# A change to a kernel

A Trainium2 kernel in Tile. Each change is traced through the code before it is run; then its result is given, and at the end why.

## The inputs

From the reference program:

~~~python
D_MODEL = 1024
BATCH = 1
SEQ = 256
DEPTH = 2
N_META = 16
EPS = 1e-6
GATE_CLAMP = 1.0 - 1e-6
CONV_DIM = D_MODEL // 2
CONV_K = 31
MLA_HEADS = D_MODEL // 128
Q_RANK = D_MODEL // 4
KV_RANK = D_MODEL // 8
NOPE_DIM = 64
ROPE_DIM = 32
V_DIM = 64
QK_DIM = NOPE_DIM + ROPE_DIM
ROPE_BASE = 10000.0
Q_BLOCK = 128
HGRN_HEADS = D_MODEL // 256
HGRN_DK = 128
HGRN_DV = (D_MODEL // 2) // HGRN_HEADS
HGRN_CHUNK = 64
D_FF = 4 * D_MODEL
N_BRANCH = 3
SPLIT_SIZES = (
    2 * CONV_DIM,
    Q_RANK,
    KV_RANK,
    ROPE_DIM,
    HGRN_HEADS * HGRN_DK,
    HGRN_HEADS * HGRN_DK,
    HGRN_HEADS * HGRN_DV,
    HGRN_HEADS * HGRN_DV,
    N_BRANCH * D_MODEL,
)
SPLIT_POINTS = tuple(int(s) for s in np.cumsum(SPLIT_SIZES)[:-1])
N_IN = int(sum(SPLIT_SIZES))
DEEPNORM_ALPHA = (2.0 * DEPTH) ** 0.25
DEEPNORM_BETA = (8.0 * DEPTH) ** -0.25
LN_EPS = 1e-5
N_ATTN_HEADS = 8
REL_BUCKETS = 32
REL_MAX_DIST = 2048
A_HEADS = 8
A_HEAD_DIM = D_MODEL // 16
A_BLOCK = 128
def setup_inputs(seed=0):
    out = dict(first_inputs(seed))
    for name, value in second_inputs(seed + 1).items():
        if name != "x":
            out[name + "_2"] = value
    return out
def setup_inputs(seed=0):
    import zlib
    import numpy as np
    out = dict(_drawn_inputs(seed))
    spreads = {}
    factors = {'conv_ln_b': 4.386,
     'q_a_norm_g': 3.512,
     'q_norm_g': 3.492,
     'k_norm_g': 3.84,
     'rel_bias_2': 4.632,
     'ab_conv_2': 2.825,
     'ab_head_norm_2': 34.105,
     'c_gate_b_2': 8.0,
     'c_cmp_pos_2': 4.663,
     'moe_br_g_2': 7.07,
     'moe_br_e_2': 26.068}
    for name, (base, spread) in spreads.items():
        noise = np.random.default_rng([zlib.crc32(name.encode()), seed]).standard_normal(out[name].shape)
        drawn = base * np.exp(spread * noise) if base else spread * noise
        out[name] = jnp.asarray(drawn.astype(out[name].dtype))
    for name, factor in factors.items():
        out[name] = (out[name] * factor).astype(out[name].dtype)
    return out
~~~

## The kernel

This version passes the check below. Parts that the changes do not touch are left out, as marked.

~~~python
import itertools
import math
from contextlib import ExitStack
import numpy as np
import concourse.bass as bass
import concourse.tile as tile
from concourse import mybir
F32 = mybir.dt.float32
F32R = mybir.dt.float32r
I32 = mybir.dt.int32
U32 = mybir.dt.uint32
AF = mybir.ActivationFunctionType
ALU = mybir.AluOpType
AX = mybir.AxisListType
PSUM = bass.MemoryType.PSUM
P = 128
D = 1024
L = 272
S = 256
NEG = -1e30
LAG = 2
SC = 1
RATE = 4
GU = 2
CAP = 128
CLAMP = float(np.float32(1.0 - 1e-6))
ALPHA = math.sqrt(2.0)
def _bucket(dist):
    n = np.maximum(dist, 0)
    nf = np.maximum(n, 1).astype(np.float32)
    large = 16 + (np.log(nf / np.float32(16)) / np.float32(math.log(2048 / 16)) * np.float32(16)).astype(np.int32)
    return np.where(n < 16, n, np.minimum(large, 31))
LEVELS = (128, 64, 32, 16, 8, 4, 2)
class Pack:
    def __init__(self):
        self.at, self.cols, self.n = {}, [], 0
    def add(self, name, a):
        a = np.asarray(a, np.float32)
        if a.shape[0] < P:
            a = np.concatenate([a, np.zeros((P - a.shape[0],) + a.shape[1:], np.float32)], 0)
        shape = a.shape[1:]
        a = a.reshape(P, -1)
        self.at[name] = (self.n, a.shape[1], shape)
        self.cols.append(a)
        self.n += a.shape[1]
    def array(self):
        return np.ascontiguousarray(np.concatenate(self.cols, 1))
def _constants():
# ... lines 49 to 55 left out
    c2.add("cos", np.tile(cos.T, (8, 1)))
    c2.add("sin", np.tile(sin.T, (8, 1)))
# ... lines 58 to 69 left out
        same = (i[:, None] // b) == (i[None, :] // b)
# ... lines 71 to 80 left out
    c3.add("rowa", np.tile(rowa, (8, 1)))
    c3.add("rowc", np.tile(rowc, (8, 1)))
    c1.add("uin", (i[:, None] <= i[None, :]).astype(np.float32))
    c1.add("pmask", np.where(i[:, None] > i[None, :], 1e30, 0.0))
    c1.add("iota", np.tile(np.where(i < CAP, i + 1, 1 << 20).astype(np.float32), (P, 1)))
    c1.add("iotap", np.where(i < CAP, i + 1, 1 << 20).astype(np.float32)[:, None])
    c1.add("four", np.tile(np.array([4, 3, 2, 1], np.float32), (P, 1)))
    return c1, c2, c3, c4
C1, C2, C3, C4 = _constants()
def _params(inp):
    p = Pack()
    def feat(a, n):
        a = np.asarray(a)
        return np.moveaxis(a.reshape(a.shape[:-1] + (n, P)), -1, 0)
    def head(a):
        return np.moveaxis(np.asarray(a), -1, 0)
# ... lines 97 to 105 left out
    p.add("qnr", np.tile(head(inp["q_norm_g"])[64:96], (4, 1)))
# ... lines 107 to 123 left out
def _param_layout():
    z = lambda *s: np.zeros(s, np.float32)
    return _params(dict(
        norm1_g=z(2, 1024), norm2_g=z(2, 1024), conv_w=z(2, 31, 512), conv_b=z(2, 512), conv_ln_g=z(2, 512),
        conv_ln_b=z(2, 512), q_a_norm_g=z(2, 256), kv_a_norm_g=z(2, 128), q_norm_g=z(2, 96), k_norm_g=z(2, 96),
        hgrn_lb_logits=z(2, 512), hgrn_norm_g=z(2, 512), ab_conv_2=z(1, 4, 1024), c_cmp_pos_2=z(1, 2, 32, 128),
        rel_bias_2=z(32, 8), ab_w_in_2=z(1, 1024, 3592), ab_gate_b_2=z(1, 8), c_w_in_2=z(1, 1024, 2584),
        c_gate_b_2=z(1, 24), ln_g_2=z(2, 2, 1024), ln_b_2=z(2, 2, 1024), moe_br_g_2=z(2, 4), moe_br_e_2=z(2, 4, 4),
        moe_wr_g_2=z(2, 1024, 4), moe_wr_e_2=z(2, 4, 1024, 4)))
PL = _param_layout()
MODE = {"pool_alloc_mode": "stack"}
class K:
    def __init__(self, ctx, tc, I, out, dbg):
        self.ctx, self.tc, self.nc, self.I, self.out, self.dbg = ctx, tc, tc.nc, I, out, dbg
        self.n = 0
    def uid(self, s):
        self.n += 1
        return f"{s}_{self.n}"
    def pool(self, name, ctx=None, bufs=1, space=None, side=None):
        kw = {} if space is None else {"space": space}
        if side is not None:
            kw["side"] = side
        return (ctx or self.ctx).enter_context(self.tc.tile_pool(name=self.uid(name), bufs=bufs, **kw))
    def t(self, pool, shape, tag, dt=F32, bufs=None):
        kw = {} if bufs is None else {"bufs": bufs}
        return pool.tile(shape, dt, tag=tag, name=self.uid(tag), **kw)
    def dump(self, name, ap):
        if name in self.dbg:
            self.nc.sync.dma_start(self.dbg[name], ap)
    def split(self, hi, lo, src, scale=None):
        nc = self.nc
        if scale is None:
            nc.scalar.copy(hi, src)
            nc.vector.tensor_tensor(out=lo, in0=src, in1=hi.bitcast(F32), op=ALU.subtract)
        else:
            nc.scalar.activation(hi, src, AF.Copy, scale=scale)
            nc.vector.scalar_tensor_tensor(
                out=lo, in0=src, scalar=scale, in1=hi.bitcast(F32), op0=ALU.mult, op1=ALU.subtract)
    def raw(self, w, k0, kt, c0, ncol, pool=None):
        raw = self.t(pool or self.W, [P, 2048], "raw")
        rv = raw[:, : kt * ncol].rearrange("p (k c) -> p k c", k=kt)
        self.nc.sync.dma_start(rv, w[k0 * P : (k0 + kt) * P, c0 : c0 + ncol].rearrange("(k p) c -> p k c", p=P))
        return rv
    def weights(self, w, k0, kt, c0, ncol, rv=None):
        if rv is None:
            rv = self.raw(w, k0, kt, c0, ncol)
        parts = []
        h = kt // 2 if kt > 1 else kt
        for j in range(0, kt, h):
            hi = self.t(self.W, [P, 1024], "whi", F32R)[:, : h * ncol].rearrange("p (k c) -> p k c", k=h)
            lo = self.t(self.W, [P, 1024], "wlo", F32R)[:, : h * ncol].rearrange("p (k c) -> p k c", k=h)
            self.split(hi, lo, rv[:, j : j + h])
            parts += [(hi[:, i], lo[:, i]) for i in range(h)]
        return parts
    def mm3(self, ps, a, b, first, last):
        mm = self.nc.tensor.matmul
        mm(ps, a[0], b[0], start=first, stop=False)
        mm(ps, a[0], b[1], start=False, stop=False)
        mm(ps, a[1], b[0], start=False, stop=last)
    @staticmethod
    def run(steps):
        for _ in steps:
            pass
    def weave(self, mains, fill, per=1):
        for _ in self.rounds(mains):
            for _ in range(per):
                next(fill, None)
    @staticmethod
    def rounds(mains):
        mains, active, more = iter(mains), [], True
        while more or active:
            new = next(mains, None)
            if new is None:
                more = False
            else:
                active.append(new)
            active = [m for m in active if next(m, K) is not K]
            yield
    def lin_ws(self, *a):
        self.run(self.lin_ws_steps(*a))
    def lin_xs(self, *a):
        self.run(self.lin_xs_steps(*a))
# ... lines 206 to 232 left out
    def lin_xs_steps(self, w, KT, c0, ncol, x, toks, evac, aux=False):
        kc = 2048 // ncol
        ch = []
        for k0 in range(0, KT, kc):
            ch += self.weights(w, k0, min(kc, KT - k0), c0, ncol)
        for i, (t0, n) in enumerate(toks):
            ps = (self.t(self.PA, [P, 512], "aux") if aux else self.t(self.PM, [P, 512], "mm"))[:n, :ncol]
            for k in range(KT):
                a = tuple(part[:, t0 : t0 + n] for part in x(k))
                self.mm3(ps, a, ch[k], k == 0, k == KT - 1)
            evac(i, ps)
            yield
    def rsqrt(self, pool, src, n, scale, eps, shape=None):
# ... lines 246 to 249 left out
        nc.vector.tensor_scalar(out=v, in0=src, scalar1=scale, scalar2=eps, op0=ALU.mult, op1=ALU.add)
        nc.vector.tensor_scalar(out=y.bitcast(I32), in0=v.bitcast(I32), scalar1=-0.5, scalar2=1597463007.0,
                                op0=ALU.mult, op1=ALU.add)
        for _ in range(3):
# ... lines 254 to 257 left out
    def starts(self, N):
        return (0, 128, 144) if N == L else (0, 128)
    def sums(self, ps, col, N, parts):
        for j, t0 in enumerate(self.starts(N)):
            for i, (ap, one) in enumerate(parts):
                self.nc.tensor.matmul(ps[:, col(j) : col(j) + 1], ap[:, t0 : t0 + P], one, start=i == 0,
                                      stop=i == len(parts) - 1)
    def spread(self, ps, r, col, N, m):
        for j, t0 in enumerate(self.starts(N)):
            lhsT = r[:, col(j) : col(j) + 1].to_broadcast([P, m])
            if t0 == 144:
                self.nc.tensor.matmul(ps[:m, 256:272], lhsT, self.ident[:, 112:128], start=True, stop=True)
            else:
                self.nc.tensor.matmul(ps[:m, t0 : t0 + P], lhsT, self.ident, start=True, stop=True)
    def rms_feat(self, pool, x, KT, g, dst, N, sq):
        st = self.t(self.PA, [P, 512], "aux")
        self.sums(st, lambda j: j, N, [(sq[:, k], self.ones[:, 0:1]) for k in range(KT)])
        self.apply_rms(pool, x, KT, g, dst, N, self.rms_spread(pool, st, KT, N))
    def rms_spread(self, pool, st, KT, N):
        n = len(self.starts(N))
        rs = self.rsqrt(pool, st[:, :n], n, 1.0 / (KT * P), 1e-6)
        rb = self.t(self.PA, [P, 512], "aux")
        self.spread(rb, rs, lambda j: j, N, P)
        return rb
    def apply_rms(self, pool, x, KT, g, dst, N, rb):
        nc = self.nc
        for k in range(KT):
            tmp = self.tmp(pool)[:, :N]
            nc.vector.scalar_tensor_tensor(out=tmp, in0=x[:, k], scalar=g[:, k : k + 1], in1=rb[:, :N],
                                           op0=ALU.mult, op1=ALU.mult)
            hi, lo = dst(k)
            self.split(hi, lo, tmp)
    def add_squares(self, pool, i, o, N):
        if i == 0:
            self.sqs = self.t(self.PA, [P, 512], "aux")
        sq = self.tmp(pool)[:, :N]
        self.nc.scalar.activation(sq, self.xT[:, i, o:], AF.Square)
        starts = self.starts(N)
        for j, t0 in enumerate(starts):
            self.nc.tensor.matmul(self.sqs[:, j : j + 1], sq[:, t0 : t0 + P], self.ones[:, 0:1], start=i + j == 0,
                                  stop=i == 7 and j == len(starts) - 1)
    def pack(self, pool, dram, lay, name):
        a = self.t(pool, [P, lay.n], name)
        self.nc.sync.dma_start(a, dram)
        def get(key, at=None):
            o, n, shape = lay.at[key]
            v = a[:, o : o + n]
            if len(shape) > 1:
                names = " ".join(f"a{i}" for i in range(len(shape)))
                v = v.rearrange(f"p ({names}) -> p {names}", **{f"a{i}": s for i, s in enumerate(shape)})
            return v
        return get
    def start(self):
        nc = self.nc
        self.PP = self.pool("persist")
        self.W = self.pool("weights", bufs=3)
        self.PM = self.pool("psmm", bufs=4, space=PSUM)
        self.PA = self.pool("psaux", bufs=4, space=PSUM)
        self.c1 = self.pack(self.PP, self.I["c1"], C1, "c1")
        self.ident = self.c1("ident")
        self.ones = self.t(self.PP, [P, P], "ones")
        nc.gpsimd.memset(self.ones, 1.0)
        self.ones512 = self.t(self.PP, [P, P], "ones512")
        nc.gpsimd.memset(self.ones512, 1.0 / 512)
    def first_block(self):
        nc = self.nc
        with ExitStack() as c:
# ... lines 325 to 327 left out
            self.xl = self.t(self.XP, [P, 8, L], "xl", F32R)
            self.lv = self.t(self.XP, [P, 8, P], "lvm", mybir.dt.uint8)
            self.read_input()
            self.c2 = self.pack(self.XP, self.I["c2"], C2, "c2")
# ... lines 332 to 335 left out
    def read_input(self):
        nc = self.nc
        with ExitStack() as c:
            ip = self.pool("inp", c)
            self.tb = 4
            toks = self.t(ip, [P, 3, D], "toks")
            nc.sync.dma_start(toks[:16, 0], self.I["meta"])
            for a in range(2):
                nc.sync.dma_start(toks[:, 1 + a], self.I["x"][0][a * P : a * P + P])
            self.par = self.pack(self.PP, self.I["par"], PL, "par")
            sm = self.t(ip, [P, 3], "insm")
            nc.gpsimd.memset(sm, 1.0)
            junk = self.t(ip, [P, 2, D], "junk")
            nc.scalar.activation(junk[:16, 0], toks[:16, 0], AF.Square, accum_out=sm[:16, 0:1])
# ... lines 350 to 353 left out
            for k in range(8):
# ... lines 355 to 358 left out
                nc.tensor.transpose(ps[:, 144:272], toks[:, 2, ks], self.ident)
                nc.scalar.copy(self.xT[:, k], ps[:, :L])
            rb = self.t(self.PA, [P, 512], "aux")
            for j, (t0, n) in enumerate(((0, 16), (16, P), (144, P))):
# ... lines 363 to 368 left out
    def bounds(self):
        nc = self.nc
        p = self.par("lbl")
        T = lambda s: self.t(self.XP, [P, 4], s)
# ... lines 373 to 393 left out
    def u(self, bp, shape, dt=F32):
        n = int(np.prod(shape[1:]))
        v = self.t(bp, [P, 1088], "u", dt, bufs=self.ub)[: shape[0], :n]
        if len(shape) > 2:
            names = " ".join(f"a{i}" for i in range(len(shape) - 1))
            v = v.rearrange(f"p ({names}) -> p {names}", **{f"a{i}": k for i, k in enumerate(shape[1:])})
        return v
    def tmp(self, bp, dt=F32):
        return self.t(bp, [P, L], "tmp", dt, bufs=self.tb)
    def layer(self, l):
        nc, I = self.nc, self.I
        o = 0 if l == 0 else 16
        N = L - o
# ... lines 407 to 415 left out
            def gates(b):
                for half in range(2):
                    tg = tgs[b, half] = self.t(bp, [P, 4, L], "tg", bufs=4)[:, :, :N]
                    yield from self.lin_ws_steps(
                        w, 8, [(3488 + b * D + half * 512 + i * P, P) for i in range(4)], xo, N,
                        lambda i, ps: nc.scalar.activation(tg[:, i], ps, AF.Tanh, scale=0.5))
# ... lines 422 to 428 left out
                    def put(i, ps):
                        m = mix[half][:, i]
                        nc.vector.scalar_tensor_tensor(out=m if first else tg[:, i], in0=tg[:, i], scalar=1.0, in1=ps,
                                                       op0=ALU.add, op1=ALU.mult)
                        if not first:
                            nc.vector.tensor_tensor(out=m, in0=m, in1=tg[:, i], op=ALU.add)
# ... lines 435 to 457 left out
            def resid(i, ps):
                xi = self.xT[:, i, o:]
                nc.vector.tensor_tensor(out=xi, in0=xi, in1=ps, op=ALU.add)
                self.add_squares(bp, i, o, N)
                self.split(self.xh[:, i, o:], self.xl[:, i, o:], xi, self.par("n2")[:, l, i : i + 1])
# ... lines 463 to 477 left out
            def relu2(i, ps):
                r = self.t(fp, [P, N], "r", bufs=3)
                nc.scalar.activation(r, ps, AF.Relu)
                q = self.t(fp, [P, N], "q", bufs=3)
                nc.vector.tensor_tensor(out=q, in0=r, in1=r, op=ALU.mult)
                self.split(hh[:, i], hl[:, i], q)
            if l == 0:
                self.tables(fp)
            def last(i, ps):
                xi = self.xT[:, i, o:]
                t = self.tmp(fp)[:, :N]
                nc.vector.tensor_tensor(out=t, in0=ps, in1=r2, op=ALU.mult)
                nc.vector.tensor_tensor(out=xi, in0=xi, in1=t, op=ALU.add)
                if l == 0:
                    self.add_squares(fp, i, 0, L)
                else:
                    self.split(self.hh[:, i], self.hl[:, i], xi)
            self.lin_ws(I["w_ff1"][l], 8, [(i * P, P) for i in range(32)], xo, N, relu2)
            self.lin_ws(I["w_ff2"][l], 32, [(i * P, P) for i in range(8)], lambda k: (hh[:, k], hl[:, k]), N, last)
    def ysplit(self, bp):
        return (self.t(bp, [P, 4, L], "yh", F32R, bufs=2), self.t(bp, [P, 4, L], "yl", F32R, bufs=2))
    def conv(self, l, bp, w, x, ys):
        nc = self.nc
        pad = self.t(bp, [P, 4, L + 30], "pad")
        nc.gpsimd.memset(pad[:, :, 0:30], 0.0)
        gt = {}
        def evac(i, ps):
            j = i % 4
            if j < 2:
                gt[j] = self.tmp(bp)
                nc.scalar.activation(gt[j], ps, AF.Tanh, scale=0.5)
            else:
                nc.vector.scalar_tensor_tensor(out=pad[:, 2 * (i // 4) + j - 2, 30:], in0=gt[j - 2], scalar=1.0,
                                               in1=ps, op0=ALU.add, op1=ALU.mult)
# ... lines 512 to 552 left out
    def rope(self, bp, src, r):
        nc = self.nc
        cos, sin, rot = self.c2("cos"), self.c2("sin"), self.c2("rot")
        ps = self.t(self.PA, [P, 512], "aux")
        nc.tensor.matmul(ps[r, :L], rot[r, r], src[r], start=True, stop=True)
        t1 = self.tmp(bp)
        nc.vector.tensor_tensor(out=t1[r], in0=ps[r, :L], in1=sin[r], op=ALU.mult)
        nc.vector.tensor_tensor(out=src[r], in0=src[r], in1=cos[r], op=ALU.mult)
        nc.vector.tensor_tensor(out=src[r], in0=src[r], in1=t1[r], op=ALU.add)
    def mla(self, l, bp, w, x, ys):
        nc, I = self.nc, self.I
# ... lines 564 to 570 left out
        def evac(i, ps):
            if i < 3:
                nc.scalar.copy(cq[:, i], ps)
                nc.scalar.activation(csq[:, i], ps, AF.Square)
            else:
                nc.scalar.activation(ksr[s32], ps[s32], AF.Square)
                nc.vector.tensor_scalar_mul(kr[s32], ps[s32], kg[s32])
# ... lines 578 to 589 left out
        for half in range(2):
# ... lines 591 to 593 left out
            ch = self.weights(I["w_ukv"][l], 0, 1, 512 * half, 512)[0]
            nc.scalar.copy(kh[s32], kr[s32].unsqueeze(1).to_broadcast([32, 4, L]))
            for h in range(4):
                ps = self.t(self.PM, [P, 512], "mm")[:64, :L]
# ... lines 598 to 602 left out
            for i, (t0, n) in enumerate([(0, P), (P, P), (256, 16)]):
                ps = self.t(self.PM, [P, 512], "mm")[:n, :256]
                self.mm3(ps, tuple(q[:, t0 : t0 + n] for q in kvx), vw, True, True)
                nc.scalar.copy(v[:n, i], ps)
            st = self.t(self.PA, [P, 512], "aux")
            for j, t0 in enumerate(self.starts(L)):
# ... lines 609 to 617 left out
            raw = self.t(self.W, [P, 2048], "raw")[:, :768].rearrange("p (k h e) -> p k h e", k=2, h=4)
            nc.sync.dma_start(raw.rearrange("p k h e -> p k (h e)"),
                              I["w_uq"][l][:, 384 * half : 384 * half + 384].rearrange("(k p) c -> p k c", p=P))
            ch = [self.t(self.W, [P, 1024], t, F32R)[:, :768].rearrange("p (k c) -> p k c", k=2) for t in ("whi", "wlo")]
# ... lines 622 to 643 left out
            sv = self.t(bp, [P, 12], "qsm", bufs=2)
            nc.gpsimd.memset(sv, 1.0)
            nc.vector.tensor_copy(sv[:, 0:8], st[:, 0:8])
            nc.vector.tensor_copy(sv[:16, 8:12], st[:16, 8:12])
            rq = self.rsqrt(bp, sv, 12, 1.0, 96e-6)
            self.rope(bp, qr, slice(0, P))
            for h in range(4):
                nc.scalar.copy(qa[s32, h], qr[32 * h : 32 * h + 32])
                rb = self.t(self.PA, [P, 512], "aux")
                self.spread(rb, rk, lambda j: 4 * j + h, L, 96)
# ... lines 654 to 659 left out
    def mla_head(self, bp, q, k, v, h, rq, pair, half, y):
# ... lines 661 to 669 left out
        sm = self.t(bp, [P, 3], "msm", bufs=2)
        nc.gpsimd.memset(mx, 0.0)
        nc.gpsimd.memset(sm, 1.0)
        parts = ((128, ps[:, 0:128], s[:, 0:128], cm[:, 256:384]),
                 (128, ps[:, 128:384], s[:, 128:384], cm[:, 128:384]),
# ... lines 675 to 697 left out
        pT = pair[h] = self.t(bp, [P, 432], "mpT", bufs=2)
        nc.scalar.copy(pT[:, 0:416], pq[:, 0:416])
        nc.vector.tensor_copy(pT[:16, 416:432], pq[:16, 416:432])
        yield
# ... lines 702 to 712 left out
    def hgrn(self, l, bp, w, x, ys):
# ... lines 714 to 716 left out
        def values():
            t4 = self.u(bp, [P, 4, L])
            def vev(i, ps):
                t = self.tmp(bp)
                nc.scalar.activation(t, ps, AF.Tanh, scale=0.5)
                nc.vector.scalar_tensor_tensor(out=t4[:, i], in0=t, scalar=1.0, in1=ps, op0=ALU.add, op1=ALU.mult)
# ... lines 723 to 725 left out
            for i, (t0, n) in enumerate([(0, P), (P, P), (256, 16)]):
                ps = self.t(self.PA, [P, 512], "aux")
                for j in range(4):
                    nc.tensor.transpose(ps[:n, j * P : j * P + P], t4[:, j, t0 : t0 + n], self.ident)
                nc.scalar.copy(vm[:, i] if i < 2 else vt, ps[:n])
            st_["v"] = (vm[:, 0], vm[:, 1], vt)
            yield
        def cols(p):
# ... lines 734 to 737 left out
            def fev(i, ps):
                nc.scalar.activation(f[:, i], ps, AF.Tanh, scale=-0.5)
                nc.vector.tensor_scalar(out=k[:, i], in0=f[:, i], scalar1=1.0,
                                        scalar2=self.lbk[:, l, 2 * p + i : 2 * p + i + 1], op0=ALU.add, op1=ALU.mult)
                nc.vector.tensor_scalar(out=f[:, i], in0=k[:, i], scalar1=-CLAMP, scalar2=1.0, op0=ALU.max,
                                        op1=ALU.add)
            yield from self.lin_ws_steps(w, 8, [(1952 + (2 * p + i) * P, P) for i in range(2)], x, L, fev)
            yield from self.lin_ws_steps(w, 8, [(1440 + (2 * p + i) * P, P) for i in range(2)], x, L,
                                         lambda i, ps: nc.scalar.copy(q[:, i], ps))
            nc.vector.tensor_tensor(out=qx, in0=q, in1=f, op=ALU.mult)
            st_[p] = (q, k, f, qx)
        def gates():
            for p in range(2):
                gs = st_["g", p] = self.u(bp, [P, 2, L])
                def gev(i, ps):
                    t = self.tmp(bp)
                    nc.scalar.activation(t, ps, AF.Tanh, scale=0.5)
                    nc.vector.scalar_tensor_tensor(out=gs[:, i], in0=t, scalar=1.0, in1=ps, op0=ALU.add, op1=ALU.mult)
                yield from self.lin_ws_steps(w, 8, [(2976 + (2 * p + i) * P, P) for i in range(2)], x, L, gev)
        def chain(p):
# ... lines 758 to 760 left out
            att = self.t(bp, [16, 2, 16], "hatt", bufs=2)
            nc.gpsimd.memset(at, 0.0)
            nc.gpsimd.memset(att, 0.0)
            def tail(n, xq):
                ps = self.t(self.PA, [P, 512], "aux")
                for h in range(2):
                    nc.tensor.matmul(ps[:16, h * 16 : h * 16 + 16], k[:, h, 256:272], xq[:, h, 256:272], start=True,
                                     stop=True)
                m = lv[:16, n, :16].unsqueeze(1).to_broadcast([16, 2, 16])
                nc.vector.copy_predicated(out=att, mask=m, data=ps[:16, :32].rearrange("p (h t) -> p h t", h=2))
            def level(n):
                B = LEVELS[n]
# ... lines 773 to 775 left out
                for h in range(2):
                    for ch in range(2):
                        o, sl = (2 * h + ch) * 64, slice(ch * P, ch * P + P)
                        nc.tensor.matmul(ps[:rows, o : o + 64], k[:, h, ch * P : ch * P + rows],
                                         qx[:, h, sl].rearrange("p (n two t) -> p n two t", two=2, t=H)[:, :, 1],
                                         start=True, stop=True)
                pv = ps[:, :256].rearrange("p (h n t) -> p h n t", h=4, t=H)
                av = at.rearrange("p h (n two t) -> p h n two t", two=2, t=H)[:, :, :, 1]
                if n <= 2:
                    for j in range(nb):
                        r = slice(j * B, j * B + H)
                        nc.scalar.copy(av[r, :, j], pv[r, :, j])
                else:
                    m = lv[:, n].rearrange("p (n two t) -> p n two t", two=2, t=H)[:, :, 1]
                    nc.vector.copy_predicated(out=av, mask=m.unsqueeze(1).to_broadcast([P, 4, nb, H]), data=pv)
                if B <= 16:
                    tail(n, qx)
# ... lines 793 to 800 left out
            TT = nc.vector.tensor_tensor
            gt = self.t(bp, [P, 2, L], "hgt", bufs=2)
            o = 0
            for n in range(6, -1, -1):
                B = LEVELS[n]
                H = B // 2
                level(n)
                yield
                N = L if B <= 16 else 256
# ... lines 810 to 822 left out
            for i in range(2):
# ... lines 824 to 827 left out
                cr = self.t(bp, [P, 160], "hcr", bufs=2)
                nc.scalar.copy(cr, ps[:, :160])
                crs.append(cr)
            yield
# ... lines 832 to 860 left out
    def to_tokens(self, src, put):
        for a in range(2):
            for half in range(2):
                ps = self.t(self.PA, [P, 512], "aux")
                for k in range(4):
                    self.nc.tensor.transpose(ps[:, k * P : k * P + P], src(4 * half + k)[:, a * P : a * P + P],
                                             self.ident)
                put(a, half, ps)
    def residual(self, a, half, ps):
        self.nc.scalar.activation(self.r[:, a, half * 512 : half * 512 + 512], ps, AF.Copy, scale=ALPHA)
    def second_block(self):
        nc, I = self.nc, self.I
# ... lines 873 to 884 left out
                    def put(a, half, ps):
                        cs = slice(half * 512, half * 512 + 512)
                        self.residual(a, half, ps)
                        self.split(self.xs[0][a][:, cs], self.xs[1][a][:, cs], ps)
# ... lines 889 to 898 left out
    def moments(self, p, src):
        nc = self.nc
        st = self.t(p, [P, 2, 2, 6], "lnst")
        mv = self.t(p, [P, 2, 2], "lnmv")
        for a in range(2):
            for i in range(2):
                nc.vector.bn_stats(st[:, a, i], src[a][i])
            nc.vector.bn_aggr(mv[:, a], st[:, a])
        return mv, lambda: self.rsqrt(p, mv[:, :, 1], 2, 1.0, 1e-5)
# ... lines 908 to 931 left out
    def last_norm(self, p, l, j, src):
        nc, I = self.nc, self.I
# ... lines 934 to 939 left out
        for a in range(2):
            for half in range(2):
# ... lines 942 to 945 left out
                nc.vector.scalar_tensor_tensor(out=z, in0=z, scalar=rs[:, a : a + 1], in1=b[:, cs], op0=ALU.mult,
                                               op1=ALU.add)
                nc.sync.dma_start(out[:, a, cs], z)
    def few_columns(self, p, w, bias, n, tag):
        nc = self.nc
# ... lines 951 to 969 left out
        def steps():
            for k in range(8):
                if k % 2 == 0:
                    ch = self.weights(wo, k, 2, 0, D)
                for a in range(2):
                    ys = tuple(q[:, k, a * P : a * P + P] for q in y)
                    for half in range(2):
                        ws = tuple(q[:, half * 512 : half * 512 + 512] for q in ch[k % 2])
                        self.mm3(acc[a][half], ys, ws, False, k == 7)
                yield
        return acc, steps()
    def tables(self, bp):
        nc = self.nc
        c3 = self.pack(bp, self.I["c3"], C3, "c3")
        self.DP = self.pool("dram", space=bass.MemoryType.DRAM)
        self.trow = {}
        ps = self.t(self.PA, [P, 512], "aux")
        nc.tensor.matmul(ps[:8], self.par("tab")[:32], c3("hot")[:32], start=True, stop=True)
        for n in ("rowa", "rowc"):
            row = self.t(bp, [8, 512], n)
            nc.vector.tensor_tensor(out=row, in0=ps[:8], in1=c3(n)[:8], op=ALU.add)
            d = self.t(self.DP, [8, 512], f"d{n}")
            nc.sync.dma_start(d, row)
            m = 256 if n == "rowa" else 384
            self.trow[n] = self.t(self.DP, [P, 8, m], f"e{n}")
            src = bass.AP(tensor=d.tensor, offset=d.offset + 127, ap=[[512, 8], [-1, P], [1, m]])
            nc.sync.dma_start(self.trow[n].rearrange("p h j -> h p j"), src)
    def bias(self, p, name, n):
        t = self.t(p, [P, 8, n], name)
        self.nc.scalar.dma_start(t, self.trow[name])
        return t
    def probs(self, bp, scores, bias, gate=None):
# ... lines 1002 to 1023 left out
        pT = self.t(bp, [P, 384], "apT", bufs=4)
        nc.scalar.copy(pT, pq[:, :384])
        yield pT
    def mixer_ab(self, bp):
        nc, I = self.nc, self.I
# ... lines 1029 to 1036 left out
        qk = self.t(bp, [P, 8, S], "bqk")
        nc.gpsimd.memset(pad[:, :, 0:3], 0.0)
        cw = self.par("bcw")
        def bev(i, ps):
            nc.scalar.copy(pad[:, i, 3:], ps)
            acc, th = self.tmp(bp)[:, :S], self.tmp(bp)[:, :S]
            nc.vector.tensor_scalar_mul(acc, pad[:, i, 0:S], cw[:, i, 0:1])
            for t in range(1, 4):
                nc.vector.scalar_tensor_tensor(out=acc, in0=pad[:, i, t : t + S], scalar=cw[:, i, t : t + 1], in1=acc,
                                               op0=ALU.mult, op1=ALU.add)
            nc.scalar.activation(th, acc, AF.Tanh, scale=0.5)
            nc.vector.scalar_tensor_tensor(out=qk[:, i], in0=th, scalar=1.0, in1=acc, op0=ALU.add, op1=ALU.mult)
# ... lines 1049 to 1051 left out
        av = self.t(bp, [P, 2, 512], "av")
        self.lin_xs(w, 8, 1024, 512, x, toks, lambda a, ps: nc.scalar.copy(av[:, a], ps))
        pair = {}
        def head(h):
            j, r = h // 2, slice(64 * (h % 2), 64 * (h % 2) + 64)
            def scores():
                ps = self.t(self.PA, [P, 512], "aux")
                nc.tensor.matmul(ps[:, 0:128], aqk[r, j, 0:128], aqk[r, 4 + j, 0:128], start=True, stop=True)
                nc.tensor.matmul(ps[:, 128:384], aqk[r, j, 128:256], aqk[r, 4 + j], start=True, stop=True)
                return ps
# ... lines 1062 to 1074 left out
        v = self.t(bp, [P, 2, 4, 130], "bv")
        nc.gpsimd.memset(v[:, :, :, 128:130], 1.0)
        sb = self.t(bp, [P, 2, 512], "sb")
        def rest():
            pf = self.few_columns(bp, self.par("abg"), self.par("abb")[:8], 8, "pf")
            yield
            g.extend(self.mlstm_gates(bp, pf))
            yield from self.lin_ws_steps(w, 8, [(1536 + i * P, P) for i in range(8)], x, S, bev)
            yield from self.lin_xs_steps(w, 8, 2560, 512, x, toks, lambda a, ps: nc.vector.tensor_copy(
                v[:, a, :, 0:128], ps.rearrange("p (h e) -> p h e", h=4)))
        def gate():
            yield from self.lin_xs_steps(w, 8, 3072, 512, x, toks, lambda a, ps: nc.scalar.activation(
                sb[:, a], ps, AF.Tanh, scale=0.5), True)
# ... lines 1088 to 1094 left out
        def memory(h):
# ... lines 1096 to 1115 left out
            nc.tensor.matmul(pn[:, 130:260], wt[:, 256:384], v[:, 1, h], start=False, stop=True)
            pv = pn[:, 0:260].rearrange("p (a e) -> p a e", a=2)
            den = self.t(bp, [P, 2], "den", bufs=2)
            st = self.t(bp, [P, 2, 6], "hst", bufs=2)
            mv = self.t(bp, [P, 2, 2], "hmv", bufs=2)
            nc.scalar.activation(den, pv[:, :, 128], AF.Abs)
            nc.vector.tensor_tensor(out=den, in0=den, in1=floor[:, :, h], op=ALU.max)
            nc.vector.reciprocal(den, den)
            for a in range(2):
                nc.vector.tensor_scalar_mul(yb[:, a, hs], pv[:, a, 0:128], den[:, a : a + 1])
                nc.vector.bn_stats(st[:, a], yb[:, a, hs])
                nc.vector.bn_aggr(mv[:, a], st[:, a : a + 1])
# ... lines 1128 to 1144 left out
    def mlstm_gates(self, bp, pf):
        nc = self.nc
        T = lambda s: self.t(bp, [P, 2, 4], s)
# ... lines 1148 to 1174 left out
    def mixer_c(self, bp):
        nc, I = self.nc, self.I
# ... lines 1177 to 1230 left out
        def dense():
            yield from self.lin_ws_steps(w, 8, [(i * P, P) for i in range(8)], x, S, lambda i, ps: nc.scalar.activation(
                q[:, i], ps, AF.Copy, scale=128.0 ** -0.5))
            nc.scalar.activation(gt, gt, AF.Tanh, scale=0.5)
            nc.vector.tensor_scalar(out=gt, in0=gt, scalar1=0.5, scalar2=0.5, op0=ALU.mult, op1=ALU.add)
        def keys():
            for b in range(2):
                yield from self.lin_ws_steps(w, 8, [(1536 + b * 512 + i * P, P) for i in range(2)], x, S,
                                             lambda i, ps: nc.vector.tensor_copy(ks[:, 2 * b + i], ps))
                yield from self.lin_xs_steps(w, 8, 1536 + b * 512 + 256, 256, x, toks,
                                             lambda a, ps: nc.scalar.copy(vs[:, b, a], ps))
        lc = self.t(bp, [P, 2, 8, 15], "lc")
        cmx = self.t(bp, [P, 2, 8], "cmx")
# ... lines 1244 to 1255 left out
            lcf, bx = lc.rearrange("p a h n -> p (a h) n"), cmx.rearrange("p a h -> p (a h)").unsqueeze(2)
            nc.vector.tensor_tensor(out=lcf, in0=lcf, in1=bx.to_broadcast([P, 16, 15]), op=ALU.subtract)
            nc.scalar.activation(lc, lc, AF.Exp)
            nc.vector.tensor_reduce(csm, lc, axis=AX.X, op=ALU.add)
            nc.vector.tensor_scalar_max(csm, csm, 1e-30)
            nc.vector.reciprocal(csm, csm)
            nc.vector.tensor_tensor(out=csm, in0=csm, in1=gt[:, :, 0:8], op=ALU.mult)
            nc.vector.tensor_tensor(out=lcf, in0=lcf,
                                    in1=csm.rearrange("p a h -> p (a h)").unsqueeze(2).to_broadcast([P, 16, 15]),
                                    op=ALU.mult)
            yield
        fill = dense()
        self.weave([compress(n) for n in range(2)], fill)
        self.run(fill)
        fill = keys()
        next(fill)
        self.weave([coarse()], fill)
        self.run(fill)
        acc, out = self.out_steps(I["c_w_out_2"][0], y)
        def head(h):
            g = h // 4
            pr = []
            for b in range(2):
                def scores():
                    ps = self.t(self.PA, [P, 512], "aux")
                    kk = ks[:, 2 * b + g]
                    nc.tensor.matmul(ps[:, 0:128], q[:, h, 0:128], kk[:, 0:128], start=True, stop=True)
                    nc.tensor.matmul(ps[:, 128:384], q[:, h, 128:256], kk, start=True, stop=True)
                    return ps
                pr.append(self.probs(bp, scores, bc[:, h], gt[:, :, 8 + 8 * b + h]))
                next(pr[b])
            yield
            pt = self.t(self.PA, [P, 512], "aux")
            for a in range(2):
                nc.tensor.transpose(pt[:15, a * P : a * P + P], lc[:, a, h], self.ident)
            pc = self.t(bp, [15, S], "pcT", bufs=2)
            nc.vector.tensor_copy(pc, pt[:15, :S])
            pT = [next(p) for p in pr]
            yield
            po = self.t(self.PA, [P, 512], "aux")
            nc.tensor.matmul(po[:, 0:256], vc[:, g], pc, start=True, stop=False)
            es = slice(g * P, g * P + P)
            for b in range(2):
                nc.tensor.matmul(po[:, 0:256], vs[:, b, 0, es], pT[b][:, 0:256], start=False, stop=False)
                nc.tensor.matmul(po[:, 128:256], vs[:, b, 1, es], pT[b][:, 256:384], start=False, stop=b == 1)
            self.split(y[0][:, h], y[1][:, h], po[:, :S])
            for _ in range(LAG):
                yield
            next(out)
        self.weave([head(h) for h in range(8)], iter(()))
        self.run(out)
        return acc
    def gelu(self, bp, ps):
        nc = self.nc
        n, m = ps.shape
        x = self.t(bp, [P, 256], "gx", bufs=2)[:n, :m]
        t = self.t(bp, [P, 256], "gy", bufs=2)[:n, :m]
        nc.scalar.copy(x, ps)
        nc.scalar.activation(t, ps, AF.Square)
        nc.vector.tensor_scalar(out=t, in0=t, scalar1=0.044715, scalar2=1.0, op0=ALU.mult, op1=ALU.add)
        nc.vector.tensor_tensor(out=t, in0=t, in1=x, op=ALU.mult)
        nc.scalar.activation(t, t, AF.Tanh, scale=math.sqrt(2.0 / math.pi))
        nc.vector.scalar_tensor_tensor(out=t, in0=t, scalar=1.0, in1=x, op0=ALU.add, op1=ALU.mult)
        nc.vector.tensor_scalar_mul(t, t, 0.5)
        return t
    def router(self, l, c):
        nc = self.nc
        p = self.pool("rt", c, side="right")
        lg = self.few_columns(p, self.par("wr")[:, l], self.par("br")[:20, l : l + 1], 20, "lg")
        T = lambda s, *d: self.t(p, [P, 2, *d], s)
        TT = lambda o, a, b, op: nc.vector.tensor_tensor(out=o, in0=a, in1=b, op=op)
        four = self.c1("four").unsqueeze(1).to_broadcast([P, 2, 4])
        m, q = T("rm", 1), T("rq", 1)
        bc4 = lambda v: v.to_broadcast([P, 2, 4])
        def first_max(x, sel):
            nc.vector.tensor_reduce(m[:, :, 0], x, axis=AX.X, op=ALU.max)
            TT(sel, x, bc4(m), ALU.is_equal)
            TT(sel, sel, four, ALU.mult)
            nc.vector.tensor_reduce(q[:, :, 0], sel, axis=AX.X, op=ALU.max)
            TT(sel, sel, bc4(q), ALU.is_equal)
        gl, sg, ex, gw = lg[:, :, 0:4], T("sg", 4), T("ex", 4), T("gw", 1)
        first_max(gl, sg)
        TT(ex, gl, bc4(m), ALU.subtract)
        nc.scalar.activation(ex, ex, AF.Exp)
        nc.vector.tensor_reduce(gw[:, :, 0], ex, axis=AX.X, op=ALU.add)
        nc.vector.reciprocal(gw, gw)
        em, el = T("em", 4, 4), T("el", 4)
        for a in range(2):
            TT(em[:, a], lg[:, a, 4:20].rearrange("p (g j) -> p j g", g=4),
               sg[:, a : a + 1, :].to_broadcast([P, 4, 4]), ALU.mult)
        nc.vector.tensor_reduce(el, em, axis=AX.X, op=ALU.add)
        s1, s2, v1, e2 = T("s1", 4), T("s2", 4), T("v1", 1), T("e2", 1)
        first_max(el, s1)
        nc.vector.tensor_copy(v1, m)
        nc.vector.scalar_tensor_tensor(out=el, in0=s1, scalar=-1e38, in1=el, op0=ALU.mult, op1=ALU.add)
        first_max(el, s2)
        TT(e2, m, v1, ALU.subtract)
        nc.scalar.activation(e2, e2, AF.Exp)
        nc.vector.tensor_scalar_add(v1, e2, 1.0)
        nc.vector.reciprocal(v1, v1)
        TT(v1, v1, gw, ALU.mult)
        TT(e2, e2, v1, ALU.mult)
        g4, m4 = T("g4", 4), T("m4", 4)
        TT(m4, s1, s2, ALU.add)
        TT(s1, s1, bc4(v1), ALU.mult)
        TT(s2, s2, bc4(e2), ALU.mult)
        TT(g4, s1, s2, ALU.add)
        self.gate, mem = T("gate", 16), T("mem", 16)
        for a in range(2):
            for src, dst in ((g4, self.gate), (m4, mem)):
                TT(dst[:, a].rearrange("p (g j) -> p g j", g=4), sg[:, a].unsqueeze(2).to_broadcast([P, 4, 4]),
                   src[:, a : a + 1, :].to_broadcast([P, 4, 4]), ALU.mult)
        ps = self.t(self.PA, [P, 512], "aux")
        uin = self.c1("uin")
        nc.tensor.matmul(ps[:, 0:16], uin, mem[:, 0], start=True, stop=True)
        nc.tensor.matmul(ps[:, 16:32], self.ones, mem[:, 0], start=True, stop=False)
        nc.tensor.matmul(ps[:, 16:32], uin, mem[:, 1], start=False, stop=True)
        nc.tensor.matmul(ps[:, 32:48], self.ones, mem[:, 0], start=True, stop=False)
        nc.tensor.matmul(ps[:, 32:48], self.ones, mem[:, 1], start=False, stop=True)
        self.place = T("place", 16)
        TT(self.place, ps[:, 0:32].rearrange("p (a e) -> p a e", a=2), mem, ALU.mult)
        over = self.t(p, [P, 1], "over")
        nc.vector.tensor_reduce(over, ps[:, 32:48], axis=AX.X, op=ALU.max)
        nc.vector.tensor_scalar(out=over, in0=over, scalar1=CAP + 0.5, scalar2=None, op0=ALU.is_gt)
        self.flag = self.t(p, [P, 1], "flag", I32)
        nc.vector.tensor_copy(self.flag, over)
        pt = self.t(self.PA, [P, 512], "aux")
        for a in range(2):
            nc.tensor.transpose(pt[:16, a * P : a * P + P], self.place[:, a], self.ident)
        self.prow = self.t(p, [16, S], "prow")
        nc.vector.tensor_copy(self.prow, pt[:16, :S])
    def expert(self, l, e, xs, gate, down, ahead=None):
        nc, I = self.nc, self.I
        p = self.MP
        ps = [None, None]
        def part(n, half):
            return I[("moe_w_gate_2", "moe_w_up_2")[n]][l, e], 4 * half, 4, 0, 512
        def first(n, half):
            if half == 0:
                ps[n] = self.t(self.PA, [P, 512], "aux")
            ch = self.weights(*part(n, half), early.get((n, half)))
            for k in range(4):
                self.mm3(ps[n], xs(4 * half + k), ch[k], half + k == 0, half + k == 4)
        early = {}
        if ahead:
            early = {q: self.raw(*part(*q), ahead) for q in ((0, 0), (0, 1))}
            yield
        first(0, 0)
        yield
        first(0, 1)
        th = self.t(p, [P, 512], "eth", bufs=2)
        nc.scalar.activation(th, ps[0], AF.Tanh, scale=0.5)
        yield
        first(1, 0)
        nc.vector.scalar_tensor_tensor(out=th, in0=th, scalar=1.0, in1=ps[0], op0=ALU.add, op1=ALU.mult)
        yield
        first(1, 1)
        nc.vector.scalar_tensor_tensor(out=th, in0=th, scalar=gate(), in1=ps[1], op0=ALU.mult, op1=ALU.mult)
        yield
        pt = self.t(self.PA, [P, 512], "aux")
        for k in range(4):
            nc.tensor.transpose(pt[:, k * P : k * P + P], th[:, k * P : k * P + P], self.ident)
        hh = self.t(p, [P, 4, P], "ehh", F32R, bufs=2)
        hl = self.t(p, [P, 4, P], "ehl", F32R, bufs=2)
        self.split(hh, hl, pt.rearrange("p (k c) -> p k c", k=4), 0.5)
        yield
        fin = []
        for half in range(2):
            ch = self.weights(I["moe_w_down_2"][l, e], 0, 4, half * 512, 512)
            pd = self.t(self.PA, [P, 512], "aux")
            for k in range(4):
                self.mm3(pd, (hh[:, k], hl[:, k]), ch[k], k == 0, k == 3)
            fin.append(down(half, pd))
            if half:
                fin[0]()
            yield
        fin[1]()
    def moe(self, l, c):
        nc = self.nc
        p = self.MP = self.pool("moe", c)
        self.EP = self.pool("early", c, bufs=2)
        xh, xl = self.xs
        iota, iotap = self.c1("iota"), self.c1("iotap")
        y = [[self.t(self.PM, [P, 512], "mm") for _ in range(2)] for _ in range(2)]
        rows, gates, back = {}, {}, {}
        def gather(q):
            oh = [self.t(p, [P, 2, P], f"oh{a}", F32R, bufs=2) for a in range(2)]
            for a in range(2):
                for j in range(2):
                    e = 2 * q + j
                    nc.vector.tensor_scalar(out=oh[a][:, j], in0=iota, scalar1=self.place[:, a, e : e + 1],
                                            scalar2=None, op0=ALU.is_equal)
            rows[q] = []
            for k in range(8):
                ks = slice(k * P, k * P + P)
                ps = self.t(self.PA, [P, 512], "aux")
                for n, xx in enumerate((xh, xl)):
                    for a in range(2):
                        nc.tensor.matmul(ps[:, 256 * n : 256 * n + 256], xx[a][:, ks],
                                         oh[a].rearrange("p j c -> p (j c)"), start=a == 0, stop=a == 1)
                t = self.t(p, [P, 512], "gx", F32R, bufs=16)
                nc.scalar.copy(t, ps)
                rows[q].append(t)
                yield
            for j in range(2):
                e = 2 * q + j
                ps = self.t(self.PA, [P, 512], "aux")
                for a in range(2):
                    nc.tensor.matmul(ps[:, 256:257], oh[a][:, j].bitcast(F32), self.gate[:, a, e : e + 1], start=a == 0,
                                     stop=a == 1)
                nc.tensor.matmul(ps[:, 0:256], self.ident[:16, e : e + 1].to_broadcast([16, P]), self.prow, start=True,
                                 stop=True)
                gates[e] = self.t(p, [P, 1], "gc", bufs=4)
                nc.vector.tensor_copy(gates[e], ps[:, 256:257])
                back[e] = self.t(p, [P, S], "oT", F32R, bufs=4)
                nc.vector.tensor_scalar(out=back[e], in0=ps[:, 0:256], scalar1=iotap[:, 0:1], scalar2=None,
                                        op0=ALU.is_equal)
                yield
        def one(e):
            q, js = e // 2, slice((e % 2) * P, (e % 2) * P + P)
            def xs(k):
                t = rows[q][k].rearrange("p (n c) -> p n c", n=2)
                return t[:, 0, js], t[:, 1, js]
            def down(half, pd):
                dh = self.t(p, [P, 512], "dh", F32R, bufs=2)
                dl = self.t(p, [P, 512], "dl", F32R, bufs=2)
                self.split(dh, dl, pd)
                def put():
                    for a in range(2):
                        ot = back[e][:, a * P : a * P + P]
                        nc.tensor.matmul(y[a][half], ot, dh, start=False, stop=False)
                        nc.tensor.matmul(y[a][half], ot, dl, start=False, stop=e == 15)
                return put
            return self.expert(l, e, xs, lambda: gates[e], down, None if e else self.EP)
        ahead = one(0)
        next(ahead)
        gate2 = self.t(p, [P, 2, 16], "gate2")
        nc.vector.tensor_scalar(out=gate2, in0=self.place, scalar1=CAP + 0.5, scalar2=None, op0=ALU.is_gt)
        nc.vector.tensor_tensor(out=gate2, in0=gate2, in1=self.gate, op=ALU.mult)
        rv = nc.values_load(self.flag[0:1, 0:1], min_val=0, max_val=1)
        with self.tc.If(rv != 0):
            for e in range(16):
                for a in range(2):
                    def down(half, pd):
                        cs = slice(half * 512, half * 512 + 512)
                        nc.vector.tensor_tensor(out=self.r[:, a, cs], in0=self.r[:, a, cs], in1=pd, op=ALU.add)
                        return lambda: None
                    ts = slice(a * P, a * P + P)
                    for _ in self.expert(l, e, lambda k: (self.hh[:, k, ts], self.hl[:, k, ts]),
                                         lambda: gate2[:, a, e : e + 1], down):
                        pass
        for _ in gather(0):
            pass
        prev, feed = None, iter(())
        for e in range(16):
            if e % 2 == 0 and e < 14:
                feed = gather(e // 2 + 1)
            cur = one(e) if e else ahead
            if e == 1:
                for a in range(2):
                    for half in range(2):
                        nc.tensor.matmul(y[a][half], self.ident, self.r[:, a, half * 512 : half * 512 + 512], start=True,
                                         stop=False)
            for step in range(4):
                next(cur)
                if prev is not None:
                    next(prev, None)
                for _ in range(GU):
                    next(feed, None)
            if e % 2:
                for _ in feed:
                    pass
            prev = cur
        for _ in prev:
            pass
        return y
def body(tc, I, out, dbg=None):
    with ExitStack() as ctx:
        k = K(ctx, tc, I, out, dbg or {})
        k.start()
        k.first_block()
        k.second_block()
_BIG = ("x", "meta", "w_in", "w_conv_out", "w_uq", "w_ukv", "w_attn_out", "w_hgrn_out", "w_out", "w_ff1", "w_ff2",
        "ln_g_2", "ln_b_2", "ab_w_in_2", "ab_head_norm_2", "ab_w_out_2", "c_w_in_2",
        "c_cmp_w1_2", "c_cmp_w2_2", "c_w_out_2", "moe_w_gate_2", "moe_w_up_2", "moe_w_down_2")
def arrays(inputs):
    a = {name: np.ascontiguousarray(inputs[name]) for name in _BIG}
    a["par"] = _params(inputs).array()
    for i, c in enumerate((C1, C2, C3, C4)):
        a[f"c{i + 1}"] = c.array()
    return a
def kernel(**inputs):
    import concourse.bacc as bacc
    from concourse.bass_utils import run_bass_kernel_spmd
    nc = bacc.Bacc("TRN2", target_bir_lowering=False, num_devices=1)
    maps, aps = {}, {}
    for name, a in arrays(inputs).items():
        maps[f"in_{name}_dram"] = a
        aps[name] = nc.dram_tensor(f"in_{name}_dram", a.shape, mybir.dt.from_np(a.dtype), kind="ExternalInput").ap()
    out = nc.dram_tensor("out_0_dram", (1, S, D), F32, kind="ExternalOutput").ap()
    with tile.TileContext(nc, **MODE) as tc:
        body(tc, aps, out)
    r = run_bass_kernel_spmd(nc, [maps], core_ids=[0])
    return r.results[0]["out_0_dram"]
~~~

## The check

Each version is built for the chip and then run in the instruction-level simulator with its race detector on. The run must end, and the outputs must be finite and agree with the reference within bounds. A version can fail by a data race, a semaphore race, a deadlock, NaN or inf, wrong values, a read of memory that it has not written, or a refusal by the build. The simulator fills memory that was never written with NaN and refuses most reads of bytes that still belong to an earlier tile. Tile gives a tile its slot at its first write; tiles of one tag take their slots in the order in which the code first writes them, while other ready work may be reordered; a deadlock over slots is found when the kernel is built.

## Change 1, to the kernel above

~~~diff
--- before.py
+++ after.py
@@ -1453,7 +1453,7 @@
                     for a in range(2):
                         nc.tensor.matmul(ps[:, 256 * n : 256 * n + 256], xx[a][:, ks],
                                          oh[a].rearrange("p j c -> p (j c)"), start=a == 0, stop=a == 1)
-                t = self.t(p, [P, 512], "gx", F32R, bufs=16)
+                t = self.t(p, [P, 512], "gx", F32R, bufs=12)
                 nc.scalar.copy(t, ps)
                 rows[q].append(t)
                 yield
@@ -1487,6 +1487,14 @@
                         nc.tensor.matmul(y[a][half], ot, dl, start=False, stop=e == 15)
                 return put
             return self.expert(l, e, xs, lambda: gates[e], down, None if e else self.EP)
+        oi = self.t(p, [P, 16], "oi", I32)
+        nc.vector.tensor_scalar(out=oi, in0=self.place[:, 0], scalar1=0.0, scalar2=None, op0=ALU.mult)
+        pv = nc.values_load(oi[0:1, 3:4], engines=[mybir.EngineType.Activation], min_val=0, max_val=128)
+        tps = self.t(p, [P, 2, 2, 256], "tpk", F32R)
+        nc.gpsimd.memset(tps.bitcast(F32), 0.0)
+        v = self.z.bitcast(F32R).rearrange("p a (k c) -> p a k c", k=8)[:, :, 0:2]
+        nc.scalar.copy(v, tps[:, :, :, bass.ds(pv, 128)])
+        nc.sync.dma_start(self.out[0][0:128, 0:128], v[:, 0, 0].bitcast(F32))
         ahead = one(0)
         next(ahead)
         gate2 = self.t(p, [P, 2, 16], "gate2")
~~~

### Trace

1. Hunks in order.
 - Hunk 1: tag "gx" in pool "moe" (bufs default 1) goes from 16 to 12 slots of [P,512] F32R, 2048 bytes each. One `gather(q)` makes eight such tiles.
 - Hunk 2: adds `oi` [P,16] I32, a load of `oi[0:1,3:4]` into a register on Activation, `tps` [P,2,2,256] F32R, a Pool memset, a ScalarE copy into a view of `self.z`, and a DMA of part of that view to `self.out[0][0:128,0:128]`.

2. Space. Removed: 4 × 2048 = 8192 bytes per partition. Added: 64 + 4096. The pool shrinks by about 4 KiB, so it closes.

3. Is the register in range? `oi` is `place * 0.0`. `place` is written by `TT(self.place, ...)` in `router` and is a finite count times a mask, so `oi` is 0. The window `bass.ds(pv,128)` on a 256-wide axis reaches at most 256 at `max_val=128`. In bounds, and Tile orders the load after its producer.

4. Are the copy's shapes and bytes sound? The source is [P,2,2,128]. Viewed as k=8, `self.z` would need 1024 columns with c=128, and `[:, :, 0:2]` also gives [P,2,2,128]. The whole of `tps` is memset first, so no unwritten byte is read. Both operands are SBUF on ScalarE, with four dims. Where `self.z` is made and whether it is live here lies in parts of `second_block` or `layer_norm` left out; no claim is made on it.

5. The DMA writes a 128 × 128 corner of the output. `last_norm` prints `nc.sync.dma_start(out[:, a, cs], z)`, which writes output too; its binding of `out` and its call site are left out. A later full store would cover the corner, and Tile tracks the accesses. Nothing here is shown to fail.

6. Now the "gx" slots. `gather(0)` is drained before the loop: tiles 0..7 fill slots 0..7. At e=0, `feed = gather(1)`. Each of the four steps does `next(cur)`, then GU=2 feeds. Trip by trip:
 - step 0: expert 0 `first(0,0)`, an "aux" tile ps[0]; gather k=0,1, gx tiles 8,9.
 - step 1: `first(0,1)`; k=2,3, tiles 10,11. Twelve slots are now full.
 - step 2: `first(1,0)`, an "aux" tile ps[1]; k=4,5, tiles 12,13.
 - step 3: `first(1,1)`; k=6,7, tiles 14,15.

 With 16 slots all fit. With 12, tile 12 needs the slot of tile 0, that is `rows[0][0]`.

7. When is tile 0 released? Its readers are `xs(k)` in expert 0 and in expert 1, since `q = e // 2` gives q=0 for both. Expert 1's read comes at e=1 step 0, in `first(0,0)`, after all of step 6 in code. Could the scheduler run expert 1's matmuls first and so free the slot? Tile 12's `nc.scalar.copy(t, ps)` may simply be placed later, so this alone is not a cycle.

8. The question turns on PSUM "aux", four slots. Each gather step takes one "aux" tile, held until its `nc.scalar.copy(t, ps)`. The copies for k=4..7 write gx tiles 12..15, first written in order, so all are held behind tile 12. Their four "aux" tiles precede expert 1's `ps[n] = self.t(self.PA, [P, 512], "aux")` in first-write order. Expert 0's ps[0] is freed by the `th` operation after `first(1,0)`, and its ps[1] after `first(1,1)`; both read only rows[0] and weights, so those slots free up and k=4..7 take all four.

9. Expert 1's ps[0] then needs an "aux" slot. That waits for the copy of k=4, which waits for gx tile 0, which waits for expert 1's matmul into ps[0]. The "psmm" pool does not help: its four "mm" tiles are `y`, and experts do not draw on it. Expert 0's own transpose tile `pt` is also an "aux" tile behind them. The cycle is closed on any order that keeps the tag orders.

10. Would later pairs fare otherwise? At e=2, `gather(2)` faces the same pattern: experts 2 and 3 hold rows[1], while tiles from rows[0] are free by then, giving four more slots than needed for only half of the new tiles. It never gets that far.

11. Weighing. The slot cycle at e=0/e=1 is certain on every schedule and is met during the build. The `self.z` write and the output store are at most possible value faults, and would come only after a successful build. The register window is closed by `oi` being 0. The forecast is a deadlock over "gx" and "aux" slots.

Verdict before the run: it deadlocks (chance of passing: 4 in 100).

### Result

The version deadlocked.

~~~text
DeadlockException: Deadlock detected!
Tile oh0_3506_19366 (needed by I-19368, InstTensorScalarPtr from kernel.py::1446) is waiting for a slot of tag 'oh0' of pool 'moe_2051' (bufs=2); all of that tag's slots are held by oh0_3307_18610, oh0_3398_18958.
Tile oh1_3507_19367 (needed by I-19370, InstTensorScalarPtr from kernel.py::1446) is waiting for a slot of tag 'oh1' of pool 'moe_2051' (bufs=2); all of that tag's slots are held by oh1_3308_18611, oh1_3399_18959.
Tile gx_3329_18695 (needed by I-18696, InstTensorCopy from kernel.py::1457) is waiting for a slot of tag 'gx' of pool 'moe_2051' (bufs=12); all of that tag's slots are held by gx_3281_18522, gx_3283_18529, gx_3285_18536, gx_3287_18543, gx_3289_18550, gx_3291_18557, gx_3293_18564, gx_3295_18571, gx_3310_18621, gx_3312_18628, gx_3319_18657, gx_3321_18664.
Tile whi_3359_18799 (needed by I-18801, InstTensorCopy from kernel.py::156) is waiting for a slot of tag 'whi' of pool 'weights_2' (bufs=3); all of that tag's slots are held by whi_3343_18748, whi_3345_18752, whi_3357_18795.
Tile aux_3341_18745 (needed by I-18756, InstMatmult from kernel.py::180) is waiting for a slot of tag 'aux' of pool 'psaux_4' (bufs=4); all of that tag's slots are held by aux_3328_18690, aux_3330_18697, aux_3337_18727, aux_3339_18734.
Tile raw_3376_18868 (needed by I-18869, InstDMACopy from kernel.py::165) is waiting for a slot of tag 'raw' of pool 'weights_2' (bufs=3); all of that tag's slots are held by raw_3356_18793, raw_3362_18817, raw_3371_18845.
If the tiles on a line above must be live at the same time, raise bufs= for their tag or give some of them another tag.
  line 1564, in kernel: with tile.TileContext(nc, **MODE) as tc:
~~~

## Trying a fix

Steps 6 to 9 found this. gx_3329 is tile 12, behind all twelve "gx" slots (bufs=12). aux_3341 is expert 1's ps[0], behind four gather tiles, aux_3328 to aux_3339. The repair must write k=4..7 after expert 1's last reads, keeping twelve slots.

~~~diff
--- before.py
+++ after.py
@@ -1529,5 +1529,5 @@
                 if prev is not None:
                     next(prev, None)
-                for _ in range(GU):
+                for _ in range(0 if e % 2 else GU // 2):
                     next(feed, None)
             if e % 2:
~~~

Even experts now feed one gather step each time, four tiles beside the eight live ones: twelve. Odd experts feed nothing until the existing drain, after `first(1, 1)` has read all of rows[q], so every slot wanted is released by earlier code. gates and back are still made before their experts. No space is added. The copy into `self.z` and the DMA, which the deadlock hid, remain the risk, since the making of `self.z` is left out. Chance of passing: 82 in 100.

The patched version passed the check.

The run confirms that twelve "gx" slots suffice in the check; the patched version was not run on a chip. It cures the fault, and gives up, in code order, the feed of k=4..7 between the steps of the even expert and that of the `gates` and `back` steps between those of the odd one. "must write k=4..7 after expert 1's last reads" asks too much: those four need tiles 0 to 3, free after `first(1, 0)`. `GU` needs care: 4 would again feed eight tiles at an even expert.

## Why change 1 failed

The deciding rule is that tiles of one tag are first written in code order, and that a slot is held until its tile's last reader. It comes from the stated check and from the build's message. Before the change, sixteen slots gave each of two neighbouring gathers eight of its own, so an evacuating copy waited at most for reads by experts that come earlier in the code, and the "aux" tiles kept moving. The waits on oh0, oh1, whi and raw are likely followers.

On a chip. The build stops while the instructions are being ordered, so no program exists and nothing reaches a chip.

The trace in hindsight. The forecast was right, by the real cause. Steps 8 and 9 decided it.

Step 7 is false in "Expert 1's read comes at e=1 step 0": `first(1, 0)` reads the same tiles again at step 2, so tile 0 is free only after that. Step 10 is false in "four more slots than needed": with `rows[1]` holding eight of twelve, four are free for eight new tiles, four short.

Steps 4 and 5 rested on left-out lines. The patched version keeps the write to `self.z`, the store to `self.out` and the window that reaches 256, and passes, so none of them fails the check.

To carry over. When `bufs` of a tag is lowered under a prefetching generator, count the tiles of the old group still to be read plus those of the new one, and follow the PSUM tiles whose evacuating copies wait on that tag to see whether they block the readers that would free it.
